# A change to a kernel

A Trainium2 kernel in raw Bass. Each change is traced through the code before it is run; then its result is given, and at the end why.

## The inputs

From the reference program:

~~~python
D_MODEL = 1024
BATCH = 1
SEQ = 1024
DEPTH = 1
HEAD_DIM = 64
ROPE_THETA = 10000.0
NORM_EPS = 1e-6
NEG_INF = -1e30
BIG = 1e4
NSA_HEADS = 8
NSA_KV_HEADS = 2
NSA_GROUP = NSA_HEADS // NSA_KV_HEADS
CMP_BLOCK = 32
CMP_STRIDE = 16
CMP_HIDDEN = 256
SLC_BLOCK = 64
SLC_TOPN = 8
SLC_LOCAL = 2
WINDOW = 512
NSA_QCHUNK = 64
DSA_HEADS = 8
IDX_HEADS = 4
IDX_DIM = 64
DSA_TOPK_MAX = 256
DSA_QCHUNK = 128
D_FF = -(-8 * D_MODEL // (3 * 256)) * 256
IN_SPLIT = (
    NSA_HEADS * HEAD_DIM,
    NSA_KV_HEADS * HEAD_DIM,
    NSA_KV_HEADS * HEAD_DIM,
    NSA_KV_HEADS * HEAD_DIM,
    NSA_KV_HEADS * HEAD_DIM,
    NSA_KV_HEADS * HEAD_DIM,
    NSA_KV_HEADS * HEAD_DIM,
    3 * NSA_HEADS,
    DSA_HEADS * HEAD_DIM,
    HEAD_DIM,
    HEAD_DIM,
    IDX_HEADS * IDX_DIM,
    IDX_DIM,
    IDX_HEADS,
    2 * D_MODEL,
)
D_IN = sum(IN_SPLIT)
kernel_name = 'hybrid_nsa_dsa_gated_block'
_drawn_inputs = setup_inputs
def setup_inputs(seed: int = 0) -> dict:
    key = jax.random.key(seed)
    ks = jax.random.split(key, 17)
    f32 = jnp.float32
    def w(k, shape, fan_in):
        return jax.random.normal(k, shape, f32) * fan_in ** -0.5
    def gain(k, shape):
        return 1.0 + 0.05 * jax.random.normal(k, shape, f32)
    return {
        'x': jax.random.normal(ks[0], (BATCH, SEQ, D_MODEL), f32),
        'norm_mix': gain(ks[1], (DEPTH, D_MODEL)),
        'w_in': w(ks[2], (DEPTH, D_MODEL, D_IN), D_MODEL),
        'cmp_pos_k': 0.1 * jax.random.normal(ks[3], (DEPTH, CMP_BLOCK, HEAD_DIM), f32),
        'cmp_w1_k': w(ks[4], (DEPTH, CMP_BLOCK * HEAD_DIM, CMP_HIDDEN), CMP_BLOCK * HEAD_DIM),
        'cmp_w2_k': w(ks[5], (DEPTH, CMP_HIDDEN, HEAD_DIM), CMP_HIDDEN),
        'cmp_pos_v': 0.1 * jax.random.normal(ks[6], (DEPTH, CMP_BLOCK, HEAD_DIM), f32),
        'cmp_w1_v': w(ks[7], (DEPTH, CMP_BLOCK * HEAD_DIM, CMP_HIDDEN), CMP_BLOCK * HEAD_DIM),
        'cmp_w2_v': w(ks[8], (DEPTH, CMP_HIDDEN, HEAD_DIM), CMP_HIDDEN),
        'w_branch_nsa': w(ks[9], (DEPTH, NSA_HEADS * HEAD_DIM, D_MODEL), NSA_HEADS * HEAD_DIM),
        'w_branch_dsa': w(ks[10], (DEPTH, DSA_HEADS * HEAD_DIM, D_MODEL), DSA_HEADS * HEAD_DIM),
        'w_out': w(ks[11], (DEPTH, D_MODEL, D_MODEL), D_MODEL),
        'norm_ffn': gain(ks[12], (DEPTH, D_MODEL)),
        'w_gate': w(ks[13], (DEPTH, D_MODEL, D_FF), D_MODEL),
        'w_up': w(ks[14], (DEPTH, D_MODEL, D_FF), D_MODEL),
        'w_down': w(ks[15], (DEPTH, D_FF, D_MODEL), D_FF),
        'norm_final': gain(ks[16], (D_MODEL,)),
    }
def setup_inputs(seed=0):
    import zlib
    import numpy as np
    out = dict(_drawn_inputs(seed))
    spreads = {}
    factors = {'norm_mix': 3.323, 'cmp_pos_k': 8.0, 'cmp_pos_v': 3.856, 'norm_ffn': 3.703}
    for name, (base, spread) in spreads.items():
        noise = np.random.default_rng([zlib.crc32(name.encode()), seed]).standard_normal(out[name].shape)
        drawn = base * np.exp(spread * noise) if base else spread * noise
        out[name] = __import__('jax').numpy.asarray(drawn.astype(out[name].dtype))
    for name, factor in factors.items():
        out[name] = (out[name] * factor).astype(out[name].dtype)
    return out
~~~

## The kernel

This version passes the check below. Parts that the changes do not touch are left out, as marked.

~~~python
from contextlib import ExitStack
import concourse.bass as bass
import numpy as np
from concourse import mybir
F32 = mybir.dt.float32
F32R = mybir.dt.float32r
BF16 = mybir.dt.bfloat16
I32 = mybir.dt.int32
ALU = mybir.AluOpType
ACT = mybir.ActivationFunctionType
X = mybir.AxisListType.X
P = 128
HD = 64
NEG = -1e30
BIG = 1e4
EPS = 1e-6
def nth(keys):
    return {k: n + 1 for n, k in enumerate(keys)}
def hybrid_block(nc, A, out, scratch):
    _, S, D = A["x"].shape
    FF = A["w_gate"].shape[2]
    NT, KT, FT = S // P, D // P, FF // P
    HALF, HT = S // 2, S // 2 // P
    H, KV, G = 8, 2, 4
# ... lines 25 to 31 left out
    HH = A["cmp_w1_k"].shape[2] // P
# ... lines 33 to 41 left out
    x_rows = A["x"][0].rearrange("(i p) d -> i p d", p=P)
    out_rows = out[0].rearrange("(i p) d -> i p d", p=P)
    w_in = A["w_in"][0].rearrange("(k p) c -> p k c", p=P)
    ctx = ExitStack()
    def sem(name):
        return ctx.enter_context(nc.semaphore(name))
    def sb(stack, name, shape, dt=F32):
        return stack.enter_context(nc.sbuf_tensor(name, shape, dt))
# ... lines 50 to 56 stand in the diff
    kbT = sb(mix, "kbT", [P, 2, S], F32R)
    v_b = sb(mix, "v_b", [P, NT, HD])
    v_slc = sb(mix, "v_slc", [P, NT, KV * HD])
    v_win = sb(mix, "v_win", [P, NT, KV * HD])
    nsa_gate = sb(mix, "nsa_gate", [P, NT, 3 * H])
    TK = list(range(TOPK // P, NT))
    sc_at = {i: sum(P * (m + 1) for m in TK if m < i) for i in TK}
# ... lines 64 to 74 left out
    one = ExitStack()
    xTh = sb(one, "xTh", [P, KT, S], F32R)
    xTl = sb(one, "xTl", [P, KT, S], F32R)
    RAW, RING = 2, 4
    def ring_memory(stack, tag):
        return ([sb(stack, f"{tag}_raw{n}", [P, 1024]) for n in range(RAW)],
                [sb(stack, f"{tag}_hi{n}", [P, 1024], F32R) for n in range(RING)],
                [sb(stack, f"{tag}_lo{n}", [P, 1024], F32R) for n in range(RING)])
# ... lines 83 to 90 left out
    with ExitStack() as s:
        XR = 4
        xr = [sb(s, f"xr{n}", [P, D]) for n in range(XR)]
        xs = [sb(s, f"xs{n}", [P, D]) for n in range(2)]
        gain1 = sb(s, "gain_mix", [P, D])
    with ExitStack() as s:
        iqT = sb(s, "iqT", [P, IH, S], F32R)
        ikT = sb(s, "ikT", [P, 2, S], F32R)
    with ExitStack() as s:
# ... lines 100 to 119 left out
    work = ExitStack()
# ... lines 121 to 149 left out
    late = ExitStack()
    raw2, hi2, lo2 = ring_memory(late, "w2")
    hrow = sb(late, "h", [P, NT, D])
    with ExitStack() as s:
        sb(s, "skip_y", [P, 11008])
        mTh = sb(s, "mTh", [P, KT, S], F32R)
        mTl = sb(s, "mTl", [P, KT, S], F32R)
        gl = [sb(s, f"gates{n}", [P, 2, HALF]) for n in range(2)]
        ma = sb(s, "ma", [P, HALF])
        mb = sb(s, "mb", [P, HALF])
        mf = [sb(s, f"merged{n}", [P, HALF]) for n in range(2)]
# ... lines 161 to 166 stand in the diff
        sg = [sb(s, f"silu{n}", [P, HALF]) for n in range(2)]
        af = [sb(s, f"act{n}", [P, HALF]) for n in range(2)]
    hn = [sb(late, f"hn{n}", [P, D]) for n in range(2)]
    gain2 = sb(late, "gain2", [P, D])
    late.close()
# ... lines 172 to 178 stand in the diff
    NCH = len(items1)
    items1 += [[(w_in[:, :, o_gm + P * j:o_gm + P * (j + 1)], 0, KT, P)] for j in range(2 * KT)]
    wa = A["w_branch_nsa"][0].rearrange("(k p) c -> p k c", p=P)
    wb = A["w_branch_dsa"][0].rearrange("(k p) c -> p k c", p=P)
    wo = A["w_out"][0].rearrange("(k p) c -> p k c", p=P)
    wg = A["w_gate"][0].rearrange("(k p) c -> p k c", p=P)
    wu = A["w_up"][0].rearrange("(k p) c -> p k c", p=P)
    wd = A["w_down"][0].rearrange("(k p) c -> p k c", p=P)
# ... lines 187 to 189 left out
    for t in range(2):
        for f in range(FT):
            items2 += [[(w[:, :, P * f:P * (f + 1)], 0, KT, P)] for w in (wg, wu)]
        for n in range(2):
            items2 += [[(wd[:, 2 * a:2 * a + 2, 512 * n:512 * (n + 1)], 0, 2, 512)] for a in range(FT // 2)]
    Z_STEPS, G_STEPS = 8 * len(ORDER), 4 * KT
    free1 = [8 * (n // 4) + 7 if n < NCH else Z_STEPS + 2 * (n - NCH) + 1 for n in range(len(items1))]
    M_STEPS, O_STEPS, F_STEPS = 2 * KT, 2 * NT, FT
    free2 = [2 * j + 1 for j in range(KT)] + [M_STEPS + 8 * (n // 4) + 7 for n in range(8)]
    for t in range(2):
        at = M_STEPS + O_STEPS + 2 * F_STEPS * t
        free2 += [at + n // 2 for n in range(2 * FT)] + [at + FT + n for n in range(FT)]
    class Ring:
        def __init__(self, tag, items, free, raw, hi, lo):
            self.items, self.free, self.raw, self.hi, self.lo = items, free, raw, hi, lo
            self.gone = []
            self.raw_in = [sem(f"{tag}_raw_in{n}") for n in range(RAW)]
            self.hi_done, self.lo_done, self.freed = sem(f"{tag}_hi"), sem(f"{tag}_lo"), sem(f"{tag}_free")
            self.landed, total = [], [0] * RAW
            for n, parts in enumerate(items):
                total[n % RAW] += 16 * len(parts)
                self.landed.append(total[n % RAW])
        def due(self, step, depth):
            return [n for n in range(depth, len(self.items)) if self.free[n - depth] == step]
        def used(self, n):
            parts = self.items[n]
            return parts[-1][1] + parts[-1][2] * parts[-1][3]
        def load(self, sp, n):
            if n >= RAW:
                sp.wait_ge(self.lo_done, n - RAW + 1)
# ... lines 220 to 222 left out
        def split_hi(self, act, n):
            act.wait_ge(self.raw_in[n % RAW], self.landed[n])
            if n >= RING:
                act.wait_ge(*self.gone[n - RING])
            u = self.used(n)
            nc.scalar.copy(self.hi[n % RING][:, 0:u], self.raw[n % RAW][:, 0:u]).then_inc(self.hi_done, 1)
        def split_lo(self, pool, n):
            pool.wait_ge(self.hi_done, n + 1)
            u = self.used(n)
            nc.gpsimd.tensor_tensor(self.lo[n % RING][:, 0:u], self.raw[n % RAW][:, 0:u],
                                    self.hi[n % RING][:, 0:u].bitcast(F32), ALU.subtract).then_inc(self.lo_done, 1)
        def parts(self, n, k):
            return tuple(x[n % RING][:, 0:self.used(n)].rearrange("p (k w) -> p k w", k=k)
                         for x in (self.hi, self.lo))
    w1 = Ring("w1", items1, free1, raw1, hi1, lo1)
    w2 = Ring("w2", items2, free2, raw2, hi2, lo2)
# ... lines 239 to 242 left out
    NA = 2 * NT
# ... lines 244 to 250 left out
    BR = {"slc": 0, "win": 1, "dsa": 2}
# ... lines 252 to 315 left out
    m_ps, m_done, mh_done, ml_done = sem("m_ps"), sem("m_done"), sem("mh"), sem("ml")
    xl_in = [sem(f"xl_in{n}") for n in range(2)]
    o_ps, h_done = sem("o_ps"), sem("h_done")
    gain_in = sem("gain_in")
    hq_done, hv_done, hd_done, hn_done = sem("hq"), sem("hv"), sem("hd"), sem("hn_done")
    ht_ps, hh_done, hl_done = sem("ht_ps"), sem("hh"), sem("hl")
    f_ps, sg_done, af_done, ah_done, al_done = sem("f_ps"), sem("sg"), sem("af"), sem("ah"), sem("al")
    d_ps, d_done, out_ready, stored = sem("d_ps"), sem("d_done"), sem("out_ready"), sem("stored")
# ... lines 324 to 332 left out
    w2.gone = [(m_ps, 2 * j + 2) for j in range(KT)]
# ... lines 334 to 344 left out
    def tok(i):
        return slice(P * i, P * (i + 1))
# ... lines 347 to 350 left out
    def windows(eng, n, done):
        for g in range(KV):
            src = kcvcT[HD * g:HD * (g + 1), n, :].rearrange("p (c s) -> p s c", s=CSTR)
            for u in range(2):
                for j in range(2):
                    last = eng.tensor_tensor(
# ... lines 357 to 372 left out
    def _(sp):
# ... lines 374 to 379 left out
        sp.dma_start(gain1[:], A["norm_mix"][0:1, :].to_broadcast([P, D])).then_inc(gain_in, 16)
        for n in range(RAW):
            w1.load(sp, n)
        sp.dma_start(cosT[:], A["rope_cos"].rearrange("(i p) d -> p i d", p=P)).then_inc(table_in, 16)
        sp.dma_start(sinT[:], A["rope_sin"].rearrange("(i p) d -> p i d", p=P)).then_inc(table_in, 16)
# ... lines 385 to 388 left out
        def spill(q):
# ... lines 390 to 397 left out
            else:
                dst, src = kD["slc" if c == CMP else "win"][:, :, tok(i)], t[:, 0:4, :]
            sp.dma_start(dst, src.bitcast(F32)).then_inc(spilled[n % 2], 16)
        for q in range(Z_STEPS + 3):
            if q < Z_STEPS:
                for n in w1.due(q, RAW + RING):
# ... lines 404 to 406 left out
        for g in range(G_STEPS):
            for n in w1.due(Z_STEPS + g, RAW + RING):
# ... lines 409 to 413 left out
        sp.wait_ge(w1.lo_done, len(items1))
# ... lines 415 to 417 left out
        for n, kv in enumerate("kv"):
            sp.dma_start(w1c[n][:], A[f"cmp_w1_{kv}"][0].rearrange("(j p) c -> p j c", p=P)).then_inc(cw_in, 16)
            for r in range(2):
                sp.dma_start(w2c[n][:, :, r, :], A[f"cmp_w2_{kv}"][0].rearrange("(a p) d -> p a d", p=P))\
                    .then_inc(cw_in, 16)
                sp.dma_start(posc[n][HD * r:HD * (r + 1), :], A[f"cmp_pos_{kv}"][0].rearrange("j d -> d j"),
# ... lines 424 to 432 left out
            set_, i = ("nsa", k) if k < NT else ("dsa", k - NT)
            if k >= 2:
                sp.wait_ge(s_ps, 16 * (k - 1) if k <= NT + 1 else NU + 8 * (k - 1 - NT))
            sp.dma_start(qt[k % 2][:].rearrange("p h t -> p (h t)").bitcast(F32), qD[set_][i])\
                .then_inc(q_in[k % 2], 16)
        sp.wait_ge(pv_ps, len(units))
# ... lines 439 to 444 stand in the diff
            if m >= 2:
                sp.wait_ge(m_done, m - 1)
            j, half = m // 2, m % 2
            for b in range(2):
                sp.dma_start(gl[m % 2][:, b, :], gD[KT * b + j, :, HALF * half:HALF * (half + 1)])\
                    .then_inc(gl_in[m % 2], 16)
        sp.wait_ge(m_done, M_STEPS)
        for o in range(O_STEPS + 2):
            for n in w2.due(M_STEPS + o - 2, RAW + RING):
                w2.load(sp, n)
            if o >= O_STEPS:
                continue
            if o >= 2:
# ... lines 458 to 480 stand in the diff
        total = [0]
        def made(ins):
            ins.then_inc(consts, 1)
            total[0] += 1
            pool.wait_ge(consts, total[0])
        def select(ap, keep, fill, first, per_row, pattern):
            made(pool.affine_select(out=ap, in_=ap, compare_op=keep, fill=fill, base=first,
# ... lines 488 to 521 left out
        def block_scores(i):
            head = c_p[:].rearrange("p (a g) w -> p g a w", a=KV)
            then(nc.gpsimd.tensor_tensor(pg[:, :, 1:65], head[:, 0], head[:, 1], ALU.add))
# ... lines 525 to 532 left out
        def block_bias(i):
# ... lines 534 to 540 left out
            for a in range(KV):
                last = nc.gpsimd.tensor_tensor(slcb[:, a, w - P:w], slcb[:, a, w - P:w], causal[:, S - P:S], ALU.add)
            last.then_inc(sb_done, 1)
        for u in range(STEPS6):
# ... lines 545 to 561 left out
            if a in ("win", "slc") and h == H - 1:
# ... lines 563 to 566 left out
                nc.gpsimd.tensor_tensor(y[:], y[:], yt[:], ALU.add).then_inc(y_done, 1)
# ... lines 568 to 570 left out
    def _(act):
        a_ = nc.scalar
        for b in range(2):
            for i in range(HT * b, HT * (b + 1)):
# ... lines 575 to 577 left out
                a_.activation(blk[i % 2][:].rearrange("p b t -> p (b t)").bitcast(F32), xr[i % XR][:], ACT.Square,
                              accum_out=stat[:, 0, i:i + 1]).then_inc(sq_done, 1)
            act.wait_ge(var_done, b + 1)
            a_.activation(stat[:, 2, HT * b:HT * b + HT], stat[:, 1, HT * b:HT * b + HT], ACT.Sqrt).then_inc(sd_done, 1)
# ... lines 582 to 588 left out
        def z_evac(q):
            c, i = zsteps[q]
            ps = psA[:, q % 4, :]
# ... lines 592 to 625 left out
        def turned_out(q):
            c, i = zsteps[q]
            for g, n in enumerate(GROUPS[c]):
                k = turned[q, g]
                ps = psT[:, (NA + k - 1) % 4, :].rearrange("p (b t) -> p b t", b=4)
# ... lines 631 to 659 left out
        for v, (i, h) in enumerate(iunits):
            act.wait_ge(id_ps, v + 1)
            ps = psA2[:, v % 2, 0:P * (i + 1)]
            a_.activation(ps, ps, ACT.Relu, scale=HD ** -0.5).then_inc(relu_done, 1)
        act.wait_ge(id_ps, len(iunits))
        stage2(NT, Z_STEPS)
        for g in range(G_STEPS):
# ... lines 667 to 671 left out
            a_.activation(gst[g % 2][:], psA[:, g % 4, :], ACT.Sigmoid).then_inc(g_out, 1)
        act.wait_ge(g_ps, G_STEPS)
        for hh in range(HH):
            act.wait_ge(ch_ps, hh + 1)
            a_.activation(hid_k[:, hh, :], psA[:, hh, 0:P], ACT.Gelu_apprx_tanh).then_inc(ch_out, 1)
        for hh in range(HH):
            act.wait_ge(ch_ps, HH + hh + 1)
            for r in range(2):
                last = a_.activation(hid_v[:, hh, :, r, :], psA[:, HH + hh, 0:P].rearrange("p (g w) -> p g w", g=KV),
# ... lines 681 to 683 left out
        a_.copy(kcm[:, :, 0, :], psT[:, 0, 0:P].rearrange("p (g w) -> p g w", g=KV)).then_inc(ck_hi, 1)
        for u in range(STEPS6):
            i = cmp_tile(u - 1, C_TURN)
            if i is not None:
# ... lines 688 to 690 left out
                a_.copy(c_pT[:].rearrange("p a t -> p (a t)"), psT[:, g6["cp", i, 0] % 2, :]).then_inc(t_act, 1)
            if y_of(u - 1):
                key = ("y", *y_of(u - 1))
                act.wait_ge(t_ps, g6[key] + 1)
                a_.copy(yTh["dsa" if key[1] == "dsa" else "nsa"][:, :, tok(key[2])],
                        psT[:, g6[key] % 2, :].rearrange("p (k t) -> p k t", k=4)).then_inc(yh_done, 1)
            v = u - E_LAG
            a, i, h = at(v)
            if a:
# ... lines 700 to 704 left out
                a_.activation(p_sb[v % PR][:, 0:n], s_sb[v % 2][:, 0:n], ACT.Exp, scale=-1.0,
                              bias=nmax[:, BR[a], i, h:h + 1],
                              accum_out=psum_p[:, BR[a], i, h:h + 1]).then_inc(p_done, 1)
            v = u - T_LAG
            if at(v)[0]:
                evac_p(act, a_.copy, v, True)
            i = cmp_tile(u, C_EXP)
            if i is not None:
# ... lines 713 to 715 left out
                a_.activation(c_p[:], c_s[:], ACT.Exp, scale=HD ** -0.5).then_inc(ce_done, 1)
        for n in range(RING):
            w2.split_hi(act, n)
        for m in range(M_STEPS):
            for n in w2.due(m, RING):
                w2.split_hi(act, n)
# ... lines 722 to 743 stand in the diff
        def act_hi(fc):
            act.wait_ge(af_done, fc + 1)
# ... lines 746 to 754 stand in the diff
                fc = FT * t + f
                for n in w2.due(step + f, RING):
                    w2.split_hi(act, n)
                act.wait_ge(f_ps, fc + 1)
# ... lines 759 to 781 stand in the diff
            for n, ((ah, al), (bh, bl)) in enumerate(pairs):
                first, last = start and n == 0, stop and n == len(pairs) - 1
                pe.matmul(ps, ah, bh, start=first, stop=False)
                pe.matmul(ps, ah, bl, start=False, stop=False)
                mm = pe.matmul(ps, al, bh, start=False, stop=last)
            return mm
        def turn4(bank, blocks):
            for n, src in enumerate(blocks):
                mm = pe.transpose(bank[:, P * n:P * (n + 1)], src, ident[:])
            return mm
        pe.wait_ge(consts, 2)
        for n in range(NA):
# ... lines 794 to 797 left out
            turn4(psT[:, n % 4, :], [xs[i % 2][:, P * k:P * (k + 1)] for k in range(4 * g, 4 * g + 4)]).then_inc(xt_ps, 1)
        def z_step(q):
# ... lines 800 to 807 left out
            for a in range(KT // 2):
                n = 4 * (q // NT) + a
                if i == 0:
                    pe.wait_ge(w1.lo_done, n + 1)
                hi, lo = w1.parts(n, 2)
                mm = three(psA[:, q % 4, 0:width],
                           [((xTh[:, 2 * a + k, tok(i)], xTl[:, 2 * a + k, tok(i)]), (hi[:, k, :], lo[:, k, :]))
                            for k in range(2)], a == 0, a == KT // 2 - 1)
                if i == NT - 1 and a < KT // 2 - 1:
                    mm.then_inc(w1.freed, 1)
            mm.then_inc(z_ps, 1)
        def z_turn(q):
            c, i = zsteps[q]
            pe.wait_ge(bl_done, q + 1)
            for g, n in enumerate(GROUPS[c]):
# ... lines 823 to 828 left out
                turn4(psT[:, (NA + k - 1) % 4, :], src).then_inc(zt_ps, 1)
# ... lines 830 to 835 left out
        def scores(ps, q_, k_hi, k_lo, n):
            for c0, c1 in seg(n):
                pe.matmul(ps[:, c0:c1], q_, k_hi[:, c0:c1], start=True, stop=False)
                mm = pe.matmul(ps[:, c0:c1], q_, k_lo[:, c0:c1], start=False, stop=True)
# ... lines 840 to 843 left out
        for v, (i, h) in enumerate(iunits):
            if v >= 2:
                pe.wait_ge(sc_done, v - 1)
            scores(psA2[:, v % 2, :], iqT[:, h, tok(i)], ikT[:, 0, :], ikT[:, 1, :], i + 1).then_inc(id_ps, 1)
        stage2(NT, Z_STEPS)
        for g in range(G_STEPS):
            n, half = NCH + g // 2, slice(HALF * (g % 2), HALF * (g % 2 + 1))
            pe.wait_ge(w1.lo_done, n + 1)
# ... lines 852 to 855 left out
            hi, lo = w1.parts(n, KT)
# ... lines 857 to 860 left out
        for n, done in ((0, cx_k), (1, cx_v)):
            pe.wait_ge(done, 8)
            for hh in range(HH):
                for j in range(JP):
                    mm = pe.matmul(psA[:, HH * n + hh, 0:P], w1c[n][:, j, P * hh:P * (hh + 1)],
                                   xc[n][:, j, :, :].rearrange("p g w -> p (g w)"), start=(j == 0), stop=(j == JP - 1))
                mm.then_inc(ch_ps, 1)
        pe.wait_ge(zt_out, len(turned))
        pe.wait_ge(ch_out, HH)
        for hh in range(HH):
            mm = pe.matmul(psT[:, 0, 0:P], w2c[0][:, hh, :, :].rearrange("p r d -> p (r d)"), hid_k[:, hh, :],
                           start=(hh == 0), stop=(hh == HH - 1))
        mm.then_inc(ck_ps, 1)
        pe.wait_ge(ch_out, 2 * HH)
        for g in range(KV):
            for hh in range(HH):
                mm = pe.matmul(psT[:, 1 + g, 0:HD], hid_v[:, hh, g, :, :].rearrange("p r w -> p (r w)"),
                               w2c[1][:, hh, 0, :], start=(hh == 0), stop=(hh == HH - 1))
            mm.then_inc(ck_ps, 1)
# ... lines 880 to 891 left out
        for u in range(STEPS6):
            v = u - T_LAG
            a, i, h = at(v)
            if a:
                pe.wait_ge(p_done, v + 1)
                for g, (c0, c1) in enumerate(seg(keys_of(a, i)[1])):
                    turn4(group(("p", v, g)), [p_sb[v % PR][:, c:c + P] for c in range(c0, c1, P)]).then_inc(t_ps, 1)
            a, i, h = at(u)
            if a:
# ... lines 901 to 906 left out
                if a == "dsa":
                    k = NT + i
                    pe.wait_ge(q_in[k % 2], 16 * (k // 2 + 1))
                    mm = scores(psA2[:, u % 2, :], qt[k % 2][:, h, :], kbT[:, 0, cols], kbT[:, 1, cols], n)
                else:
# ... lines 912 to 914 left out
                    mm = scores(psA2[:, u % 2, :], qt[i % 2][:, h, :], kk[:, h // G, 0, cols], kk[:, h // G, 1, cols], n)
                mm.then_inc(s_ps, 1)
            v = u - V_LAG
            a, i, h = at(v)
            if a:
# ... lines 920 to 923 left out
                bank = accumulator((a, i)) if h == 0 else psT[:, 2 + o6[a, i] % 2, :]
                for k in range(n):
# ... lines 926 to 929 left out
                    mm = pe.matmul(bank[:, HD * h:HD * (h + 1)], pT[v % 2][:, k, :], val, start=(k == 0), stop=(k == n - 1))
                mm.then_inc(pv_ps, 1)
            i = cmp_tile(u, 0)
            if i is not None:
                pe.wait_ge(q_in[i % 2], 16 * (i // 2 + 1))
                bank = group(("cs", i, 0))
                for h in range(H):
                    ps, q_ = bank[:, HD * h:HD * (h + 1)], qt[i % 2][:, h, :]
                    pe.matmul(ps, q_, kcm[:, h // G, 0, :], start=True, stop=False)
                    mm = pe.matmul(ps, q_, kcm[:, h // G, 1, :], start=False, stop=True)
                mm.then_inc(t_ps, 1)
            i = cmp_tile(u, C_TURN)
            if i is not None:
                pe.wait_ge(cp_done, i + 1)
                turn4(group(("cp", i, 0)), [c_p[:, 2 * n:2 * n + 2, :].rearrange("p a w -> p (a w)") for n in range(4)])\
                    .then_inc(t_ps, 1)
            i = cmp_tile(u, C_OUT)
            if i is not None:
                pe.wait_ge(t_act, act_took["cp", i, 0])
                bank = group(("co", i, 0))
                for n in range(4):
                    mm = pe.matmul(bank[:, P * n:P * (n + 1)], c_pT[:, n, :], vbd[:, 2 * n // G, :], start=True, stop=True)
                mm.then_inc(t_ps, 1)
            if y_of(u):
# ... lines 954 to 956 left out
                turn4(group(("y", a, i)), [y[:, P * k:P * (k + 1)] for k in range(4)]).then_inc(t_ps, 1)
        pe.wait_ge(t_dve, len(dve_took))
        pe.wait_ge(s_done, len(units))
        for m in range(M_STEPS):
            j, half = m // 2, slice(HALF * (m % 2), HALF * (m % 2 + 1))
            pe.wait_ge(w2.lo_done, j + 1)
            if m >= 2:
                pe.wait_ge(m_done, m - 1)
            hi, lo = w2.parts(j, KT)
            for b, set_ in enumerate(("nsa", "dsa")):
                mm = three(psA[:, 2 * (m % 2) + b, :],
# ... lines 968 to 981 stand in the diff
                mm = three(psA[:, o % 4, :], [((mTh[:, 2 * a + k, tok(i)], mTl[:, 2 * a + k, tok(i)]), (hi[:, k, :], lo[:, k, :]))
                                              for k in range(2)], a == 0, a == KT // 2 - 1)
# ... lines 984 to 1006 stand in the diff
                    pe.wait_ge(w2.lo_done, item + 1)
                    hi, lo = w2.parts(item, KT)
                    mm = three(psA[:, 2 * (fc % 2) + b, :],
# ... lines 1010 to 1039 stand in the diff
        seq = [0]
        def signal(ins):
            ins.then_inc(dve_seq, 1)
            seq[0] += 1
            return seq[0]
        def then(ins):
            ins.then_inc(dve_seq, 1)
            seq[0] += 1
            dve.wait_ge(dve_seq, seq[0])
        def rstd(st, c):
            then(v_.reciprocal(st[:, 3, c], st[:, 2, c]))
            then(v_.tensor_tensor(st[:, 4, c], st[:, 3, c], st[:, 3, c], ALU.mult))
            then(v_.tensor_tensor(st[:, 4, c], st[:, 4, c], st[:, 1, c], ALU.mult))
            then(v_.tensor_scalar(st[:, 4, c], st[:, 4, c], -0.5, 1.5, ALU.mult, ALU.add))
            then(v_.tensor_tensor(st[:, 3, c], st[:, 3, c], st[:, 4, c], ALU.mult))
        def x_lo(i):
            for n in (2 * i, 2 * i + 1):
                g = n % 2
                dve.wait_ge(xh_done, n + 1)
                v_.tensor_tensor(xTl[:, 4 * g:4 * g + 4, tok(i)], psT[:, n % 4, :].rearrange("p (k t) -> p k t", k=4),
                                 xTh[:, 4 * g:4 * g + 4, tok(i)].bitcast(F32), ALU.subtract).then_inc(xl_done, 1)
        for b in range(2):
            c = slice(HT * b, HT * (b + 1))
            dve.wait_ge(sq_done, HT * (b + 1))
            v_.tensor_scalar(stat[:, 1, c], stat[:, 0, c], 1.0 / D, EPS, ALU.mult, ALU.add).then_inc(var_done, 1)
            dve.wait_ge(var_done, b + 1)
            dve.wait_ge(sd_done, b + 1)
            rstd(stat, c)
            for i in range(HT * b, HT * (b + 1)):
                if i == 0:
                    dve.wait_ge(gain_in, 16)
                if i >= 2:
                    dve.wait_ge(xt_ps, 2 * (i - 1))
                v_.scalar_tensor_tensor(out=xs[i % 2][:], in0=xr[i % XR][:], scalar=stat[:, 3, i:i + 1], in1=gain1[:],
                                        op0=ALU.mult, op1=ALU.mult).then_inc(xs_done, 1)
                if i % HT:
                    x_lo(i - 1)
            x_lo(HT * b + HT - 1)
        def rope(q):
# ... lines 1079 to 1092 left out
            for col, n in ROPED[c]:
# ... lines 1094 to 1097 left out
                for lo_, hi_ in ((0, HD // 2), (HD // 2, 0)):
                    sin = sinT[:, i, lo_:lo_ + HD // 2].unsqueeze(1).to_broadcast([P, n, HD // 2])
                    last = v_.tensor_tensor(tmp[:, :, lo_:lo_ + HD // 2], src[:, :, hi_:hi_ + HD // 2], sin, ALU.mult)
            then(last)
            for col, n in ROPED[c]:
                w = n * HD
                last = v_.tensor_tensor(out_of(col, w), out_of(col, w), rot[:, col:col + w], ALU.add)
            last.then_inc(rope_done, 1)
        def block_lo(q):
# ... lines 1107 to 1110 left out
            for col, n, b in QBLK[c]:
                last = v_.tensor_tensor(t[:, b:b + n, HD:P], heads(r[:, col:col + n * HD], n),
                                        t[:, b:b + n, 0:HD].bitcast(F32), ALU.subtract)
            for col, b in KBLK[c]:
                last = v_.tensor_tensor(t[:, b + 1, :].rearrange("p (r d) -> p r d", r=2),
# ... lines 1116 to 1124 left out
        for v, (i, h) in enumerate(iunits):
# ... lines 1126 to 1129 left out
            v_.scalar_tensor_tensor(out=score_of(i), in0=psA2[:, v % 2, 0:n], scalar=iw[:, i, h:h + 1],
                                    in1=causal[:, S - n:S] if h == 0 else score_of(i),
                                    op0=ALU.mult, op1=ALU.add).then_inc(sc_done, 1)
# ... lines 1133 to 1195 left out
        def cmp_bias(i):
# ... lines 1197 to 1199 left out
            v_.tensor_tensor(c_s[:], heads(psT[:, g6["cs", i, 0] % 2, :], H),
                             cmpb[:, i, :].unsqueeze(1).to_broadcast([P, H, 64]), ALU.add).then_inc(t_dve, 1)
# ... lines 1202 to 1207 left out
        def cmp_recip(i):
            dve.wait_ge(dve_seq, c_summed[i])
            if i == 0:
                then(v_.reciprocal(c_st[:, 2, :], c_st[:, 1, :]))
                v_.tensor_scalar(c_st[:, 2, :], c_st[:, 2, :], seen[:, 0:1], None, ALU.mult).then_inc(cr_done, 1)
# ... lines 1213 to 1215 left out
        def block_ranks(i):
            dve.wait_ge(bs_done, i - TOPN // 2 + 1)
            for a in range(KV):
# ... lines 1219 to 1221 left out
                last = v_.tensor_tensor(cmp_b[:, a], other, own, ALU.is_equal)
            then(last)
            for a in range(KV):
                last = v_.tensor_tensor(cmp_b[:, a], cmp_b[:, a], lower[:], ALU.mult)
# ... lines 1226 to 1230 left out
            v_.tensor_scalar(rk[:], rk[:], TOPN - 0.5, NEG, ALU.is_gt, ALU.mult).then_inc(rank_done, 1)
        def unit_scores(u):
# ... lines 1233 to 1246 left out
            v_.tensor_tensor_reduce(out=s_sb[u % 2][:, 0:w], in0=psA2[:, u % 2, 0:w], in1=bias, scale=-(HD ** -0.5),
                                    scalar=3e38, op0=ALU.add, op1=ALU.min,
                                    accum_out=nmax[:, BR[a], i, h:h + 1]).then_inc(s_done, 1)
# ... lines 1250 to 1256 left out
        def scaled(a, i):
            ps = heads(psT[:, 2 + o6[a, i] % 2, :], H)
# ... lines 1259 to 1269 left out
            v_.tensor_tensor(heads(target[:], H), ps, r, ALU.mult).then_inc(o_out, 1)
        def cmp_out(i):
# ... lines 1272 to 1275 left out
            v_.tensor_tensor(heads(ya[(n - 1) % 2][:], H), heads(psT[:, g6["co", i, 0] % 2, :], H),
                             nsa_gate[:, i, 0:H].unsqueeze(2).to_broadcast([P, H, HD]), ALU.mult).then_inc(t_dve, 1)
        rowed, c_summed = {}, {}
        for u in range(STEPS6):
# ... lines 1280 to 1283 left out
            if y_of(u - 1):
# ... lines 1285 to 1287 left out
                v_.tensor_tensor(yTl[set_][:, :, tok(i)], psT[:, g6[key] % 2, :].rearrange("p (k t) -> p k t", k=4),
                                 yTh[set_][:, :, tok(i)].bitcast(F32), ALU.subtract).then_inc(t_dve, 1)
# ... lines 1290 to 1311 left out
        def merged_lo(m):
            j, half = m // 2, slice(HALF * (m % 2), HALF * (m % 2 + 1))
            dve.wait_ge(mh_done, m + 1)
            v_.tensor_tensor(mTl[:, j, half], mf[m % 2][:], mTh[:, j, half].bitcast(F32), ALU.subtract).then_inc(ml_done, 1)
        for m in range(M_STEPS):
            dve.wait_ge(m_ps, m + 1)
            dve.wait_ge(gl_in[m % 2], 32 * (m // 2 + 1))
            if m >= 1:
                dve.wait_ge(m_done, m)
            v_.tensor_tensor(ma[:], psA[:, 2 * (m % 2), :], gl[m % 2][:, 0, :], ALU.mult)
            then(v_.tensor_tensor(mb[:], psA[:, 2 * (m % 2) + 1, :], gl[m % 2][:, 1, :], ALU.mult))
            if m >= 2:
                dve.wait_ge(mh_done, m - 1)
                dve.wait_ge(ml_done, m - 1)
            v_.tensor_tensor(mf[m % 2][:], ma[:], mb[:], ALU.add).then_inc(m_done, 1)
# ... lines 1327 to 1389 stand in the diff
def rope_tables(seq):
    half = HD // 2
    freq = (10000.0 ** (-np.arange(half, dtype=np.float64) / half)).astype(np.float32)
    angle = np.arange(seq, dtype=np.float32)[:, None] * freq[None, :]
    cos, sin = np.cos(angle), np.sin(angle)
    return np.concatenate([cos, cos], 1), np.concatenate([-sin, sin], 1)
def kernel(**inputs):
# ... lines 1397 to 1403 left out
    A = {name: nc.dram_tensor(f"in_{name}_dram", a.shape, F32, kind="ExternalInput").ap() for name, a in arrays.items()}
    out = nc.dram_tensor("out_dram", (1, seq, d), F32, kind="ExternalOutput").ap()
    nt = seq // P
    scratch = {name: nc.dram_tensor(f"scratch_{name}", shape, F32, kind="Internal").ap() for name, shape in {
        "q_nsa": (nt, P, 8 * P), "q_dsa": (nt, P, 8 * P), "k_slc": (P, 4, seq), "k_win": (P, 4, seq),
        "gates": (2 * d // P, P, seq)}.items()}
    hybrid_block(nc, A, out, scratch)
    r = run_bass_kernel_spmd(nc, [feeds], core_ids=[0])
    return np.asarray(r.results[0]["out_dram"])
~~~

## The check

Each version is built for the chip and then run in the instruction-level simulator with its race detector on. The run must end, and the outputs must be finite and agree with the reference within bounds. A version can fail by a data race, a semaphore race, a deadlock, NaN or inf, wrong values, a read of memory that it has not written, or a refusal by the build. The simulator fills memory that was never written with NaN and refuses most reads of bytes that still belong to an earlier tile.

## Change 1, to the kernel above

~~~diff
--- before.py
+++ after.py
@@ -50,7 +50,7 @@
     base, mix = ExitStack(), ExitStack()
     ident = sb(base, "ident", [P, P])
     stat = sb(base, "stat", [P, 5, 8])
-    hstat = sb(base, "h_stat", [P, 4, 5, 4])
+    hstat = sb(base, "h_stat", [P, 2, 5, NT])
     causal = sb(mix, "causal_bias", [P, S], BF16)
     winb = sb(mix, "window_bias", [P, WIN + P], BF16)
     cmpb = sb(mix, "cmp_bias", [P, NT, 64])
@@ -161,6 +161,8 @@
         xl = [gl[n][:, 0, :] for n in range(2)]
     hTh = sb(late, "hTh", [P, KT, HALF], F32R)
     hTl = sb(late, "hTl", [P, KT, HALF], F32R)
+    with ExitStack() as s:
+        squares = sb(s, "squares", [P, D])
     aTh = sb(late, "aTh", [P, FT, HALF], F32R)
     aTl = sb(late, "aTl", [P, FT, HALF], F32R)
     with ExitStack() as s:
@@ -172,7 +174,9 @@
     base.close()
     psA = ctx.enter_context(nc.psum_tensor("psA", [P, 4, 512], F32))
     psT = ctx.enter_context(nc.psum_tensor("psT", [P, 4, 512], F32))
-    psA2 = psA[:].rearrange("p (a b) c -> p a (b c)", a=2)
+    psA2, psT2 = (ps[:].rearrange("p (a b) c -> p a (b c)", a=2) for ps in (psA, psT))
+    TURN_AT = [12, 13, 14, 14]
+    OUT_AT = 6
     def chunk_items(src, first, width):
         return [[(src[:, 2 * n:2 * n + 2, first:first + width], 0, 2, width)] for n in range(KT // 2)]
     items1 = sum((chunk_items(w_in, *COLS[c]) for c in ORDER), [])
@@ -439,6 +443,7 @@
         sp.wait_ge(t_dve, len(dve_took))
         for n in range(RAW + RING):
             w2.load(sp, n)
+        sp.dma_start(gain2[:], A["norm_ffn"][0:1, :].to_broadcast([P, D])).then_inc(gain_in, 16)
         for m in range(M_STEPS):
             for n in w2.due(m - 2, RAW + RING):
                 w2.load(sp, n)
@@ -458,23 +463,25 @@
                 sp.wait_ge(h_done, o - 1)
             n, i = o // NT, o % NT
             sp.dma_start(xl[o % 2], x_rows[i][:, 512 * n:512 * (n + 1)]).then_inc(xl_in[o % 2], 16)
-        sp.wait_ge(h_done, O_STEPS)
-        sp.dma_start(gain2[:], A["norm_ffn"][0:1, :].to_broadcast([P, D])).then_inc(gain_in, 16)
+        def store(i):
+            sp.wait_ge(out_ready, i + 1)
+            sp.dma_start(out_rows[i], hrow[:, i, :]).then_inc(stored, 16)
         for t in range(2):
             at_ = M_STEPS + O_STEPS + 2 * FT * t
             for f in range(FT):
                 for n in w2.due(at_ + f, RAW + RING):
                     w2.load(sp, n)
-            if t == 0:
-                sp.wait_ge(hn_done, 2 * HT)
-                sp.dma_start(gain2[:], A["norm_final"].rearrange("(a d) -> a d", a=1).to_broadcast([P, D]))\
-                    .then_inc(gain_in, 16)
+                if t == 1 and OUT_AT <= f - 1 < OUT_AT + HT:
+                    store(f - 1 - OUT_AT)
             for a in range(FT):
                 for n in w2.due(at_ + FT + a, RAW + RING):
                     w2.load(sp, n)
-            for b in range(HT):
-                sp.wait_ge(out_ready, HT * t + b + 1)
-                sp.dma_start(out_rows[HT * t + b], hrow[:, HT * t + b, :]).then_inc(stored, 16)
+                if t == 0 and a == FT // 2 - 1:
+                    sp.wait_ge(hn_done, NT)
+                    sp.dma_start(gain2[:], A["norm_final"].rearrange("(a d) -> a d", a=1).to_broadcast([P, D]))\
+                        .then_inc(gain_in, 16)
+        for i in range(HT, NT):
+            store(i)
         sp.wait_ge(stored, 16 * NT)
     @block.gpsimd
     def _(pool):
@@ -722,22 +729,19 @@
             act.wait_ge(m_done, m + 1)
             j, half = m // 2, m % 2
             a_.copy(mTh[:, j, HALF * half:HALF * (half + 1)], mf[m % 2][:]).then_inc(mh_done, 1)
-        for o in range(O_STEPS):
-            for n in w2.due(M_STEPS + o, RING):
-                w2.split_hi(act, n)
-        def norm_squares(r, t):
-            for b in range(HT):
-                if b >= 2:
-                    act.wait_ge(hq_done, HT * r + b - 1)
-                a_.activation(hn[b % 2][:], hrow[:, HT * t + b, :], ACT.Square, accum_out=hstat[:, r, 0, b:b + 1])\
-                    .then_inc(hq_done, 1)
-            act.wait_ge(hv_done, r + 1)
-            a_.activation(hstat[:, r, 2, :], hstat[:, r, 1, :], ACT.Sqrt).then_inc(hd_done, 1)
-        def turn_h(t):
-            for n in range(8 * t, 8 * t + 8):
-                b, g = n // 2 % HT, n % 2
+        def squared(r, i, scratch):
+            if r == 0 and i >= 1:
+                act.wait_ge(hq_done, i)
+            a_.activation(scratch, hrow[:, i, :], ACT.Square, accum_out=hstat[:, r, 0, i:i + 1]).then_inc(hq_done, 1)
+        def root(r, c, n):
+            act.wait_ge(hv_done, n)
+            a_.activation(hstat[:, r, 2, c], hstat[:, r, 1, c], ACT.Sqrt).then_inc(hd_done, 1)
+        def turned_h(i):
+            b = i % HT
+            for g in range(2):
+                n = 2 * i + g
                 act.wait_ge(ht_ps, n + 1)
-                if t and n == 8:
+                if n == 8:
                     act.wait_ge(f_ps, FT)
                 a_.copy(hTh[:, 4 * g:4 * g + 4, tok(b)], psT[:, n % 4, :].rearrange("p (k t) -> p k t", k=4))\
                     .then_inc(hh_done, 1)
@@ -746,9 +750,20 @@
             if fc >= FT:
                 act.wait_ge(d_ps, 8)
             a_.copy(aTh[:, fc % FT, :], af[fc % 2][:]).then_inc(ah_done, 1)
-        act.wait_ge(h_done, O_STEPS)
-        norm_squares(0, 0)
-        turn_h(0)
+        for o in range(O_STEPS):
+            for n in w2.due(M_STEPS + o - 1, RING):
+                w2.split_hi(act, n)
+            if o >= NT:
+                act.wait_ge(h_done, o + 1)
+                squared(0, o - NT, squares[:])
+            if o == O_STEPS - HT - 1:
+                root(0, slice(0, HT), 1)
+            for b in range(HT):
+                if o == TURN_AT[b] + 1:
+                    turned_h(b)
+        for n in w2.due(M_STEPS + O_STEPS - 1, RING):
+            w2.split_hi(act, n)
+        root(0, slice(HT, NT), 2)
         for t in range(2):
             step = M_STEPS + O_STEPS + 2 * FT * t
             for f in range(FT):
@@ -759,23 +774,28 @@
                 if fc >= 2:
                     act.wait_ge(af_done, fc - 1)
                 if f < 2:
-                    act.wait_ge(ht_ps, 16 if t else 8)
-                    act.wait_ge(hq_done, HT * (3 if t else 1))
+                    act.wait_ge(ht_ps, 2 * HT * (t + 1))
                 a_.activation(sg[fc % 2][:], psA[:, 2 * (fc % 2), :], ACT.Silu).then_inc(sg_done, 1)
                 if f >= 1:
                     act_hi(fc - 1)
+                if t == 1 and f < HT:
+                    if f == 0:
+                        act.wait_ge(d_done, 8)
+                    squared(1, f, psT2[:, f % 2, :])
+                if t == 1 and f == HT:
+                    root(1, slice(0, HT), 3)
             act_hi(FT * t + FT - 1)
-            if t == 0:
-                act.wait_ge(al_done, FT)
-                norm_squares(1, 1)
-                turn_h(1)
             for a in range(FT):
                 for n in w2.due(step + FT + a, RING):
                     w2.split_hi(act, n)
-            act.wait_ge(d_done, 8 * (t + 1))
-            if t == 1:
-                act.wait_ge(al_done, 2 * FT)
-            norm_squares(2 + t, t)
+                if t == 0 and a % 2 and a // 2 < HT:
+                    turned_h(HT + a // 2)
+        for b in range(HT):
+            act.wait_ge(d_done, 12 + b + 1)
+            if b >= 2:
+                act.wait_ge(hq_done, NT + HT + b - 1)
+            squared(1, HT + b, psA2[:, b % 2, :])
+            root(1, slice(HT + b, HT + b + 1), 4 + b)
     @block.tensor
     def _(pe):
         def three(ps, pairs, start=True, stop=True):
@@ -968,14 +988,26 @@
                            [((hi[:, 4 * b + k, :], lo[:, 4 * b + k, :]), (yTh[set_][:, k, half], yTl[set_][:, k, half]))
                             for k in range(4)])
             mm.then_inc(m_ps, 1)
-        pe.wait_ge(ml_done, M_STEPS)
-        pe.wait_ge(m_done, M_STEPS)
+        def turn_h(i):
+            pe.wait_ge(hn_done, i + 1)
+            for g in range(2):
+                n = 2 * i + g
+                if n >= 4:
+                    pe.wait_ge(hl_done, n - 3)
+                turn4(psT[:, n % 4, :], [hn[i % 2][:, P * k:P * (k + 1)] for k in range(4 * g, 4 * g + 4)])\
+                    .then_inc(ht_ps, 1)
         for o in range(O_STEPS):
             n, i = o // NT, o % NT
             if o >= 4:
                 pe.wait_ge(h_done, o - 3)
+            else:
+                pe.wait_ge(m_done, M_STEPS - 1 + o // 2)
             for a in range(KT // 2):
                 item = KT + 4 * n + a
+                if o == 0:
+                    pe.wait_ge(ml_done, 4 * a + 3)
+                elif o == HT:
+                    pe.wait_ge(ml_done, M_STEPS)
                 if i == 0:
                     pe.wait_ge(w2.lo_done, item + 1)
                 hi, lo = w2.parts(item, 2)
@@ -984,23 +1016,19 @@
                 if i == NT - 1 and a < KT // 2 - 1:
                     mm.then_inc(w2.freed, 1)
             mm.then_inc(o_ps, 1)
-        def turn_h(t):
-            for n in range(8 * t, 8 * t + 8):
-                b, g = n // 2, n % 2
-                pe.wait_ge(hn_done, b + 1)
-                if n >= 4:
-                    pe.wait_ge(hl_done, n - 3)
-                turn4(psT[:, n % 4, :], [hn[b % 2][:, P * k:P * (k + 1)] for k in range(4 * g, 4 * g + 4)])\
-                    .then_inc(ht_ps, 1)
-        turn_h(0)
-        pe.wait_ge(h_done, O_STEPS)
+            for b in range(HT):
+                if TURN_AT[b] == o:
+                    turn_h(b)
+        pe.wait_ge(h_done, O_STEPS - 2)
         item = KT + 8
         for t in range(2):
             pe.wait_ge(hl_done, 8 * (t + 1))
-            if t:
-                pe.wait_ge(d_done, 4)
             for f in range(FT):
                 fc = FT * t + f
+                if fc == 1:
+                    pe.wait_ge(h_done, O_STEPS)
+                if t == 1 and f < 2:
+                    pe.wait_ge(d_done, 4)
                 if fc >= 2:
                     pe.wait_ge(af_done, fc - 1)
                 for b in range(2):
@@ -1010,30 +1038,39 @@
                                [((hi[:, k, :], lo[:, k, :]), (hTh[:, k, :], hTl[:, k, :])) for k in range(KT)])
                     item += 1
                 mm.then_inc(f_ps, 1)
-            if t == 0:
-                turn_h(1)
-            pe.wait_ge(al_done, FT * (t + 1))
+            def down(n, a, b, item):
+                banks, end = psA if n == 0 else psT, a == FT // 2 - 1
+                if a == 0:
+                    if n == 0:
+                        pe.wait_ge(af_done, FT * (t + 1) - 1 + b // 2)
+                    elif t == 1:
+                        pe.wait_ge(d_done, 8)
+                        pe.wait_ge(hd_done, 3)
+                    else:
+                        pe.wait_ge(hl_done, 2 * NT)
+                hi, lo = w2.parts(item, 2)
+                mm = three(banks[:, b, :],
+                           [((aTh[:, 2 * a + k, tok(b)], aTl[:, 2 * a + k, tok(b)]), (hi[:, k, :], lo[:, k, :]))
+                            for k in range(2)], a == 0, end)
+                if end:
+                    mm.then_inc(d_ps, 1)
+                return mm
             for n in range(2):
-                if n == 0:
-                    pe.wait_ge(af_done, FT * (t + 1))
-                else:
-                    pe.wait_ge(hl_done, 16)
-                    if t:
-                        pe.wait_ge(d_done, 8)
-                banks = psA if n == 0 else psT
-                for a in range(FT // 2):
-                    pe.wait_ge(w2.lo_done, item + 1)
-                    hi, lo = w2.parts(item, 2)
-                    end = a == FT // 2 - 1
+                together = RING if (t, n) == (1, 1) else 1
+                for a in range(FT // 2 - together + 1):
+                    for k in range(together if a == FT // 2 - together else 1):
+                        pe.wait_ge(w2.lo_done, item + k + 1)
+                    pe.wait_ge(al_done, FT * t + 2 * a + 2)
+                    if a == FT // 2 - together:
+                        pe.wait_ge(al_done, FT * (t + 1))
                     for b in range(HT):
-                        mm = three(banks[:, b, :],
-                                   [((aTh[:, 2 * a + k, tok(b)], aTl[:, 2 * a + k, tok(b)]), (hi[:, k, :], lo[:, k, :]))
-                                    for k in range(2)], a == 0, end)
-                        if end:
-                            mm.then_inc(d_ps, 1)
-                    if not end:
+                        for k in range(together if a == FT // 2 - together else 1):
+                            mm = down(n, a + k, b, item + k)
+                    if a < FT // 2 - 1 and together == 1 or a < FT // 2 - together:
                         mm.then_inc(w2.freed, 1)
                     item += 1
+                    if (t, n) == (0, 0) and a % 2 and a // 2 < HT:
+                        turn_h(HT + a // 2)
     @block.vector
     def _(dve):
         v_ = nc.vector
@@ -1327,63 +1364,82 @@
             if m >= 1:
                 merged_lo(m - 1)
         merged_lo(M_STEPS - 1)
+        def rooted(r, c, n, squares_done):
+            dve.wait_ge(hq_done, squares_done)
+            v_.tensor_scalar(hstat[:, r, 1, c], hstat[:, r, 0, c], 1.0 / D, EPS, ALU.mult, ALU.add).then_inc(hv_done, 1)
+            dve.wait_ge(hv_done, n)
+            dve.wait_ge(hd_done, n)
+            rstd(hstat[:, r], c)
+        def normed(i):
+            if i >= 2:
+                dve.wait_ge(ht_ps, 2 * (i - 1))
+            v_.scalar_tensor_tensor(out=hn[i % 2][:], in0=hrow[:, i, :], scalar=hstat[:, 0, 3, i:i + 1], in1=gain2[:],
+                                    op0=ALU.mult, op1=ALU.mult).then_inc(hn_done, 1)
+        def h_lo(i):
+            for g in range(2):
+                n = 2 * i + g
+                dve.wait_ge(hh_done, n + 1)
+                v_.tensor_tensor(hTl[:, 4 * g:4 * g + 4, tok(i % HT)], psT[:, n % 4, :].rearrange("p (k t) -> p k t", k=4),
+                                 hTh[:, 4 * g:4 * g + 4, tok(i % HT)].bitcast(F32), ALU.subtract).then_inc(hl_done, 1)
+        def act_lo(fc):
+            dve.wait_ge(ah_done, fc + 1)
+            v_.tensor_tensor(aTl[:, fc % FT, :], af[fc % 2][:], aTh[:, fc % FT, :].bitcast(F32), ALU.subtract)\
+                .then_inc(al_done, 1)
+        def scaled_out(i):
+            v_.scalar_tensor_tensor(out=hrow[:, i, :], in0=hrow[:, i, :], scalar=hstat[:, 1, 3, i:i + 1],
+                                    in1=gain2[:], op0=ALU.mult, op1=ALU.mult).then_inc(out_ready, 1)
+        def down_sum(t, n, b):
+            dve.wait_ge(d_ps, 8 * t + 4 * n + b + 1)
+            piece = hrow[:, HT * t + b, 512 * n:512 * (n + 1)]
+            v_.tensor_tensor(piece, piece, (psA if n == 0 else psT)[:, b, :], ALU.add).then_inc(d_done, 1)
         for o in range(O_STEPS):
             n, i = o // NT, o % NT
             dve.wait_ge(o_ps, o + 1)
             dve.wait_ge(xl_in[o % 2], 16 * (o // 2 + 1))
             v_.tensor_tensor(hrow[:, i, 512 * n:512 * (n + 1)], psA[:, o % 4, :], xl[o % 2], ALU.add).then_inc(h_done, 1)
-        def norm(r, t):
-            dve.wait_ge(hq_done, HT * (r + 1))
-            v_.tensor_scalar(hstat[:, r, 1, :], hstat[:, r, 0, :], 1.0 / D, EPS, ALU.mult, ALU.add).then_inc(hv_done, 1)
-            dve.wait_ge(hv_done, r + 1)
-            dve.wait_ge(hd_done, r + 1)
-            rstd(hstat[:, r], slice(0, HT))
-            dve.wait_ge(gain_in, 16 * min(r + 2, 3) if r != 1 else 32)
+            if o == O_STEPS - HT - 1:
+                rooted(0, slice(0, HT), 1, HT)
+                dve.wait_ge(gain_in, 32)
+                normed(0)
+                normed(1)
             for b in range(HT):
-                i = HT * t + b
-                if r < 2:
-                    if b >= 2:
-                        dve.wait_ge(ht_ps, 8 * t + 2 * (b - 1))
-                    v_.scalar_tensor_tensor(out=hn[b % 2][:], in0=hrow[:, i, :], scalar=hstat[:, r, 3, b:b + 1], in1=gain2[:],
-                                            op0=ALU.mult, op1=ALU.mult).then_inc(hn_done, 1)
-                    if b >= 1:
-                        h_lo(t, b - 1)
-                else:
-                    v_.scalar_tensor_tensor(out=hrow[:, i, :], in0=hrow[:, i, :], scalar=hstat[:, r, 3, b:b + 1],
-                                            in1=gain2[:], op0=ALU.mult, op1=ALU.mult).then_inc(out_ready, 1)
-            if r < 2:
-                h_lo(t, HT - 1)
-        def h_lo(t, b):
-            for g in range(2):
-                n = 8 * t + 2 * b + g
-                dve.wait_ge(hh_done, n + 1)
-                v_.tensor_tensor(hTl[:, 4 * g:4 * g + 4, tok(b)], psT[:, n % 4, :].rearrange("p (k t) -> p k t", k=4),
-                                 hTh[:, 4 * g:4 * g + 4, tok(b)].bitcast(F32), ALU.subtract).then_inc(hl_done, 1)
-        def act_lo(fc):
-            dve.wait_ge(ah_done, fc + 1)
-            v_.tensor_tensor(aTl[:, fc % FT, :], af[fc % 2][:], aTh[:, fc % FT, :].bitcast(F32), ALU.subtract)\
-                .then_inc(al_done, 1)
-        norm(0, 0)
+                if o == TURN_AT[b] + 1:
+                    h_lo(b)
+                    if b + 2 < HT:
+                        normed(b + 2)
+        rooted(0, slice(HT, NT), 2, NT)
         for t in range(2):
             for f in range(FT):
                 fc = FT * t + f
                 dve.wait_ge(sg_done, fc + 1)
+                if f < 2:
+                    dve.wait_ge(ht_ps, 2 * HT * (t + 1))
                 if fc >= 2:
                     dve.wait_ge(ah_done, fc - 1)
                     dve.wait_ge(al_done, fc - 1)
                 v_.tensor_tensor(af[fc % 2][:], sg[fc % 2][:], psA[:, 2 * (fc % 2) + 1, :], ALU.mult).then_inc(af_done, 1)
                 if f >= 1:
                     act_lo(fc - 1)
+                if t == 1 and f == OUT_AT - 1:
+                    rooted(1, slice(0, HT), 3, NT + HT)
+                    dve.wait_ge(gain_in, 48)
+                if t == 1 and OUT_AT <= f < OUT_AT + HT:
+                    scaled_out(f - OUT_AT)
             act_lo(FT * t + FT - 1)
             if t == 0:
-                norm(1, 1)
+                dve.wait_ge(al_done, FT)
+                normed(HT)
+                normed(HT + 1)
+                for b in range(HT):
+                    h_lo(HT + b)
+                    if b + 2 < HT:
+                        normed(HT + b + 2)
             for n in range(2):
                 for b in range(HT):
-                    dve.wait_ge(d_ps, 8 * t + 4 * n + b + 1)
-                    piece = hrow[:, HT * t + b, 512 * n:512 * (n + 1)]
-                    v_.tensor_tensor(piece, piece, (psA if n == 0 else psT)[:, b, :], ALU.add).then_inc(d_done, 1)
-            dve.wait_ge(d_done, 8 * (t + 1))
-            norm(2 + t, t)
+                    down_sum(t, n, b)
+                    if (t, n) == (1, 1):
+                        rooted(1, slice(HT + b, HT + b + 1), 4 + b, NT + HT + b + 1)
+                        scaled_out(HT + b)
     ctx.close()
 INS = ["x", "norm_mix", "w_in", "cmp_pos_k", "cmp_w1_k", "cmp_w2_k", "cmp_pos_v", "cmp_w1_v", "cmp_w2_v",
        "w_branch_nsa", "w_branch_dsa", "w_out", "norm_ffn", "w_gate", "w_up", "w_down", "norm_final"]
~~~

### Trace

1. Hunks in order.
- `hstat` becomes `[P, 2, 5, NT]`.
- `squares` takes a closed stack between `hTl` and `aTh`.
- `psT2`, `TURN_AT` and `OUT_AT` are added.
- SP: the first `gain2` load moves before the merge, stores move into the second half's gate/up loop, and the final gain waits on `hn_done` 8.
- ACT: the O loop now uses `w2.due(M_STEPS + o - 1, RING)`, with squares, root and turned-out tiles inside it. The FFN loop gains squares into PSUM.
- PE: transposes sit inside the O loop and the first down loop. `al_done` waits are stepped, and the last four down items run together.
- DVE: `rooted`, `normed` and `h_lo` are spread over the same places.

2. Space. Old `hstat` is 4·5·4·4 = 320 B and the new one is 2·5·8·4 = 320 B. With X the end of `hrow`, `hTh` and `hTl` end at X+32768. `squares` ends at X+36864, below `mTh` at X+44032 (`skip_y` is 11008·4). `aTh` starts again at X+32768, so the peak is unchanged. The new low tenant therefore does not touch `mTh` while O matmuls read it.

3. Does `aTh` overwrite `squares` unordered? Both writers are ACT. `root(0, slice(HT, NT), 2)` waits `hv_done` 2, which DVE raises only after `hq_done` 8. All eight squares are complete before `act_hi(0)`.

4. `hn` shares bytes with `sg` and `af`, because their stack closes first. ACT's `sg` write and DVE's `af` write for f < 2 both wait `ht_ps` 8 (then 16), so the transposes have read `hn`. Before `normed(4)`, DVE waits `al_done` 22. That follows the last `af` reads, and `sg` was read by DVE itself before `af_done`. The aliasing is ordered in both directions.

5. Early `gain2`: it lies at X+131072, above `mf`, which ends at X+125952. Not all earlier tenants of that address are in printed lines. SP has waited `pv_ps` and all of `t_dve` before the load. `gain_in` runs 16, 32, 48, and the third DMA follows `hn_done` 8, after every `normed` read. Nothing printed contradicts the move.

6. ACT's ring schedule, run by hand. `M_STEPS` is 16 and `due` returns n where `self.free[n - depth] == step`. `free2` begins 1, 3, 5, 7, 9, 11, 13, 15, then four of 23 and four of 31.
- Before the M loop, `split_hi` runs for items 0 to 3.
- M loop, `w2.due(m, RING)`: m=1 gives item 4, m=7 gives item 7, m=15 gives item 11 because `free2[7]` is 15.
- The old O loop began at `due(16)`, the next unserved step.
- The new O loop begins with o=0, which is `due(15)`. That is item 11 again.

7. Does anything suppress the second call? The M loop's `for n in w2.due(m, RING)` is printed and not altered; its range reaches m=15. `due` keeps no record of what was served. The SP side uses `m - 2` in the M loop and `M_STEPS + o - 2` in the O loop, so it is continuous; the ACT pair uses m and then 16+o−1, so it overlaps by one step. The trailing `due(M_STEPS + O_STEPS - 1)` serves step 31 once, since the O loop now ends at 30. Item 11 is split twice.

8. The second `split_hi(act, 11)` waits `raw_in[1]` at `landed[11]` and `gone[7] = (m_ps, 16)`. Both already held for the first call. It then copies `raw[1]` into `hi[3]` once more and adds 1 to `hi_done`.

9. What orders this second write against readers of `hi[3]`? Pool's `split_lo(11)` waits `hi_done` 12, raised by the first copy, and reads `hi[3]` and `raw[1]`. Between the two copies ACT waits `m_done` 16, which follows `m_ps` 16. Of `lo_done`, PE's m=15 itself waits only for 8. Nothing makes ACT wait for Pool's item 11. PE reads `hi[3]` at o=0, a=3 after `lo_done` 12 and `ml_done` 15, neither of which follows the second copy. The rewrite is thus unordered with two engines' reads. Equal values do not order the accesses.

10. `raw[1]` as well. SP loads item 13 at o=1, since `free2[7]` is 15 and 16+1−2 = 15. `load` waits `lo_done` 12, which follows the first copy and Pool only. The DMA write to `raw[1]` is unordered with ACT's second read of it.

11. The count is now one ahead. Item 11's duplicate makes `hi_done` 13, and `split_lo(12)` waits exactly 13. ACT's real split of item 12 comes at o=8 (`due(23)`), when `hi_done` would reach 14. Pool can therefore subtract against `hi[0]` still holding item 8, and `lo_done` 13 lets PE go on with a stale pair. Every later item inherits this lead. It is one ACT stream of increments, so the semaphore's own order is not what breaks; the buffers are.

12. Other places, briefly. In the first down loop PE calls `turn_h(4..7)` at a = 1, 3, 5, 7. `turn_h(6)` needs `hl_done` 9, supplied by `h_lo(4)` after ACT's `turned_h(4)` at a=1, so no cycle appears. SP's wait for `hn_done` 8 at a=10 needs `ht_ps` 12, given after PE's a=3. With `together` 4 the last block runs a = 7 to 10. Those four items fit the four ring slots, given frees for a = 3 to 6.

13. PSUM squares: `squared(1, f, psT2[:, f % 2, :])` waits `d_done` 8 at f=0, and PE waits `hd_done` 3 before writing `psT` in the last quarter. ACT may read SBUF and write fp32 PSUM. These places hold on the printed lines.

14. Weighing: the repeated split of item 11 occurs on every schedule, at the merge-to-O boundary. Its first consequence is ACT rewriting `hi[3]` beside Pool's and PE's reads, followed by `raw[1]` against the DMA. Stale lo parts and wrong values come later. The forecast is that the race detector stops the version on a data race.

Verdict before the run: it fails with a data race (chance of passing: 4 in 100).

### Result

The version failed with a data race.

~~~text
RaceCondition: Single-core race (core 0)
WRITE(w2_hi3) without proper synchronization with prior op READ(w2_hi3) which is Pool instruction #166, but this WRITE is only synchronized with Pool instructions through #165.
Prior Instruction I-1078 :  PL TensorTensor wait:S[w2_hi]>=12 out=[dt.float32r@w2_lo3_set:[[1024, 128], [1, 1024]]] in=[dt.float32@w2_raw1_set:[[1024, 128], [1, 1024]], dt.float32@w2_hi3_set:[[1024, 128], [1, 1024]]] op=AluOpType.subtract  update:S[w2_lo]++1
Current Instruction I-3331 : ACT TensorCopy wait:S[m_ps]>=16 out=[dt.float32r@w2_hi3_set:[[1024, 128], [1, 1024]]] in=[dt.float32@w2_raw1_set:[[1024, 128], [1, 1024]]]  update:S[w2_hi]++1
~~~

## Trying a fix

Steps 6 to 9: I-1078 is Pool's `split_lo(11)`, #166; I-3331 is ACT's repeated `split_hi(act, 11)`, ordered only through #165. The merge loop must lag one step too. Separately, ACT's `root` at `f == HT` awaits `hv_done` 3, raised by DVE at f=5 after ACT's later `sg_done`: deadlock.

~~~diff
--- before.py
+++ after.py
@@ -725,5 +725,5 @@
             w2.split_hi(act, n)
         for m in range(M_STEPS):
-            for n in w2.due(m, RING):
+            for n in w2.due(m - 1, RING):
                 w2.split_hi(act, n)
             act.wait_ge(m_done, m + 1)
@@ -783,5 +783,5 @@
                         act.wait_ge(d_done, 8)
                     squared(1, f, psT2[:, f % 2, :])
-                if t == 1 and f == HT:
+                if t == 1 and f == OUT_AT - 1:
                     root(1, slice(0, HT), 3)
             act_hi(FT * t + FT - 1)
~~~

ACT now serves steps -1 to 14 in the merge, 15 to 30 in the O loop and 31 after it, so each item is split once. Item 11 moves to o=0, still before any `h_done` wait; SP's load of item 13 waits for it without a cycle. ACT's root meets DVE's `rooted` at f=5, after `act_hi`. The remaining risk is a left-out line, such as an earlier tenant of `gain2` or the later `gone` counts. Chance of passing: 85 in 100.

The patched version passed the check.

The run confirms that both patched lines together pass; neither was run alone, so the deadlock at `f == HT` rests on the code, and the patched version was not run on a chip. The patch cures the repeated split and restores the count in `hi_done`. It gives up one step of lead: ACT splits items 4 to 11 one merge step later, item 11 at o=0. No part of the change is taken back.

## Why change 1 failed

The message gives the deciding rule: a write must be synchronized with the earlier read of the same bytes. The old O loop began at `due(M_STEPS + o)`, one step after the merge loop ended, which protected these lines.

On the chip the second copy rewrites equal bytes unless SP's load of item 13 has by then reached `raw[1]`. The early count lets Pool pass its wait for item 12 and use a stale hi part. The printed wait of `split_lo` allows that; Pool's calls for this ring stand in left-out lines, and the wrong values were not run.

The trace in hindsight. The forecast was right, and steps 6 to 9 decided it. The race in step 10 and the stale pair in step 11 follow from the code, but no run showed them.

Step 13 is false: "These places hold on the printed lines." At t=1, f=4, ACT has raised `sg_done` to 27 when it waits in `root` for `hv_done` 3. DVE raises that only at f=5, after waiting for `sg_done` 28, so neither engine can go on. No run showed this deadlock, since the race came first. The patched version calls `root` at f=5, after `sg_done` 28. Step 5 rests partly on left-out lines.

To carry over. When a ring's step offset changes in one loop, list the items served on both sides of the loop boundary and check that each is served exactly once. When a wait is placed inside a software pipeline, check that the partner's signal does not need a later step of the waiting engine.
